# A change to a kernel

A Trainium2 kernel in raw Bass. Each change is traced through the code before it is run; then its result is given, and at the end why.

## The inputs

From the reference program:

~~~python
D_MODEL = 1024
BATCH = 1
SEQ = 512
DEPTH = 2
GRID_W = 64
CTX_LEN = 256
N_MIXERS = 4
RMS_EPS = 1e-6
D_FF = 4 * D_MODEL
GA_HEAD_DIM = 128
GA_N_HEADS = D_MODEL // GA_HEAD_DIM
GA_N_KV = 2
GA_GROUP = GA_N_HEADS // GA_N_KV
ROPE_THETA = 10000.0
Q_BLOCK = 128
HY_ORDER = 2
HY_SHORT = 3
HY_FILTER_HIDDEN = 64
HY_BANDS = 16
HY_EMB = 1 + 2 * HY_BANDS
HY_DECAY_SHORT = 0.3
HY_DECAY_LONG = 1.5
HY_TARGET = 1e-2
SSM_D_INNER = 2 * D_MODEL
SSM_HEAD_DIM = 64
SSM_N_HEADS = SSM_D_INNER // SSM_HEAD_DIM
SSM_GROUPS = 4
SSM_D_STATE = 128
SSM_CONV = 3
SSM_CHUNK = 128
SSM_GN = SSM_GROUPS * SSM_D_STATE
SSM_IN_DIM = 2 * SSM_D_INNER + 2 * SSM_GN + 2 * SSM_N_HEADS
NA_HEAD_DIM = 64
NA_N_HEADS = D_MODEL // NA_HEAD_DIM
NA_KH = 8
NA_KW = 16
kernel_name = 'hybrid_dit_interleaved_prefix_ctx'
~~~

The reference program's inputs, by name, type and shape:

~~~text
x: float32 [1, 512, 1024]
c: float32 [1, 1024]
ctx: float32 [1, 256, 1024]
c_ctx: float32 [1024]
ada_w: float32 [2, 1024, 6144]
ada_b: float32 [2, 6144]
norm_g: float32 [2, 4, 1024]
mlp_w1: float32 [2, 1024, 4096]
mlp_w2: float32 [2, 4096, 1024]
ga_w_in: float32 [1, 1024, 1536]
ga_q_gain: float32 [1, 128]
ga_k_gain: float32 [1, 128]
ga_w_out: float32 [1, 1024, 1024]
hy_w_in: float32 [1, 1024, 3072]
hy_conv_w: float32 [1, 3, 3072]
hy_conv_b: float32 [1, 3072]
hy_f_w1: float32 [1, 33, 64]
hy_f_b1: float32 [1, 64]
hy_f_w2: float32 [1, 64, 64]
hy_f_b2: float32 [1, 64]
hy_f_w3: float32 [1, 64, 4096]
hy_f_freq: float32 [1, 2, 64]
hy_skip: float32 [1, 2, 1024]
hy_w_out: float32 [1, 1024, 1024]
ssm_w_in: float32 [0, 1024, 5184]
ssm_conv_w: float32 [0, 3, 3072]
ssm_conv_b: float32 [0, 3072]
ssm_dt_bias: float32 [0, 2, 32]
ssm_a_log: float32 [0, 2, 32]
ssm_d: float32 [0, 32]
ssm_norm_g: float32 [0, 2048]
ssm_w_out: float32 [0, 2048, 1024]
na_w_in: float32 [0, 1024, 3072]
na_rpb: float32 [0, 16, 15, 31]
na_w_out: float32 [0, 1024, 1024]
~~~

## The kernel

This version passes the check below. Parts that the changes do not touch are left out, as marked.

~~~python
import math
from contextlib import ExitStack
import concourse.bass as bass
import concourse.mybir as mybir
import numpy as np
F32 = mybir.dt.float32
F32R = mybir.dt.float32r
ALU = mybir.AluOpType
ACT = mybir.ActivationFunctionType
AX = mybir.AxisListType
P = 128
D = 1024
KC = D // P
NT = 512
NC = 256
# ... lines 16 to 21 left out
QT = NT // P
EPS = 1e-6
FH = 64
NFEAT = 33
GRID_W = 64
QUARTERS = 4
QKV_ORDER = (0, 1, 2, 3, 8, 9, 4, 5, 6, 7, 10, 11)
# ... lines 29 to 44 left out
ADA_RING = 4
ADA_HEAD = 8
ADA_OUT = 24
ADA_ATT = 8
ADA_QUARTER = 16
ADA_ROWS = 80
C_G, C_AB, C_QG, C_KG = 0, 64, 160, 161
C_CW, C_CB, C_SK, C_F = 162, 234, 258, 274
NCOLS = 280
CE, CO, SE, SO, CEI, SEI = range(6)
# ... lines 55 to 58 left out
def build(nc, xT, ctxT, cT, cols, wpack, ahead, apack, fw1, fw2, fw3, featsT, decay, tables, consts, ropes, fdram, out):
    with ExitStack() as ctx:
        def sb(name, shape, dt=F32, stack=ctx):
            return stack.enter_context(nc.sbuf_tensor(name, shape, dt))
        def sem(name):
            return ctx.enter_context(nc.semaphore(name))
        raw = sb("raw", [P, 2, D])
        with ExitStack() as area:
            ablk = sb("ablk", [P, ADA_RING, 4, NT], F32, area)
        whi = sb("whi", [P, 4, D], F32R)
        wlo = sb("wlo", [P, 4, D], F32R)
        araw = sb("araw", [P, 2, D])
        x = sb("x", [P, KC, NT])
        hhi = sb("hhi", [P, KC, NT], F32R)
# ... lines 73 to 78 stand in the diff
        cs = sb("cs", [P, KC, 2])
        ce = sb("ce", [P, KC, 2])
        mods = sb("mods", [P, 96 + 16])
        gain = sb("gain", [P, 2, 4, KC])
# ... lines 83 to 92 left out
        tap2 = sb("tap2", [P, 2, NT])
        ident, ones = (cst[:, n, :] for n in range(2))
        y = S[:, 0:KC, :]
        with ExitStack() as area:
# ... lines 97 to 102 stand in the diff
            vhi = sb("vhi", [P, KT, NKV, HD], F32R, area)
            vlo = sb("vlo", [P, KT, NKV, HD], F32R, area)
            phi = sb("phi", [P, 2, KT, 2 * P], F32R, area)
            plo = sb("plo", [P, 2, KT, 2 * P], F32R, area)
        with ExitStack() as area:
# ... lines 108 to 110 left out
            ctxs = sb("ctxs", [P, KC, NC], F32, area)
# ... lines 112 to 124 left out
        AB = ctx.enter_context(nc.psum_tensor("bank01", [P, 2, NT], F32))
        B2 = ctx.enter_context(nc.psum_tensor("bank2", [P, NT], F32))
        B3 = ctx.enter_context(nc.psum_tensor("bank3", [P, NT], F32))
        SC = ctx.enter_context(nc.psum_tensor("bank45", [P, 2, NT], F32))
        SD = ctx.enter_context(nc.psum_tensor("bank67", [P, 2, NT], F32))
        SCD = (SC, SD)
        small_in = sem("small_in")
# ... lines 132 to 143 stand in the diff
        yacc_done = sem("yacc_done")
        yg_done = sem("yg_done")
        xsquare_done = sem("xsquare_done")
# ... lines 147 to 158 left out
        ahead_in = [sem(f"ahead_in{n}") for n in range(ADA_RING)]
        ahead_used = sem("ahead_used")
# ... lines 161 to 168 left out
        sin_arg = sem("sin_arg")
        sin_done = sem("sin_done")
        fmlp_done = sem("fmlp_done")
        thi_done = sem("thi_done")
        tlo_done = sem("tlo_done")
# ... lines 174 to 179 stand in the diff
        fdft_done = sem("fdft_done")
        fodd_done = sem("fodd_done")
        fout_done = sem("fout_done")
        xsq_done = sem("xsq_done")
        xss_done = sem("xss_done")
        csq_done = sem("csq_done")
        css_done = sem("css_done")
        sd_done = sem("sd_done")
# ... lines 188 to 190 left out
        ht_done = sem("ht_done")
        hhi_done = sem("hhi_done")
        h_done = sem("h_done")
# ... lines 194 to 238 left out
        own_act = sem("own_act")
        own_dve = sem("own_dve")
        own_pool = sem("own_pool")
# ... lines 242 to 249 stand in the diff
            if u in UNIT_Q:
                h = UNIT_Q.index(u)
                JOBS.append((u, AB[:, u % 2, :], NT, turn, False, ghi[:, h, :], glo[:, h, :]))
            elif u in UNIT_K:
# ... lines 254 to 259 left out
        def value_of(n):
            _, _, w, r, key, hi, lo = JOBS[n]
# ... lines 262 to 285 left out
        XH = [S[:, 4 + j % 4, :] for j in range(KC)]
# ... lines 287 to 290 left out
        UNIT_TAPS = (es[:, 1, :], tap2[:, 1, :])
# ... lines 292 to 298 left out
        NEXT_UNIT = (U_MLP0, U_HY, U_MLP1)
        FIRST_BANKS = (AB[:, 0, :], AB[:, 1, :], SC[:, 0, :])
        X_GROUPS = KC // 2
# ... lines 302 to 307 stand in the diff
            if k < 2:
                return araw[:, k, :]
            if early:
                return S[:, 4 + 2 * k:6 + 2 * k, :].rearrange("p a b -> p (a b)")
            return amore[:, k - 2, :]
        def gcol(l, n, j):
            return gain[:, l, n, j:j + 1]
        def shift(l, t, j, v=0):
            return mods[:, 96 * v + 48 * l + t + j:96 * v + 48 * l + t + j + 1]
        class Own:
            def __init__(self, eng, s):
                self.eng, self.s, self.n = eng, s, 0
            def __call__(self, ins):
                self.wait(self.mark(ins))
            def mark(self, ins):
                self.n += 1
                ins.then_inc(self.s, 1)
                return self.n
            def wait(self, n):
                self.eng.wait_ge(self.s, n)
        def complex_product(own, op, t, c, s, fp, fq):
# ... lines 329 to 331 left out
            n = own.mark(op(fp, s, fp, ALU.mult))
            own.wait(m)
            m = own.mark(op(fq, s, fq, ALU.mult))
            own.wait(n)
            last = op(c, c, fp, ALU.add)
# ... lines 337 to 392 stand in the diff
                    u0 += 1
                with sp.Fori(0, (u1 - u0) // 2) as i:
                    for s in range(2):
                        load_unit(u0 + 2 * i + s, s)
# ... lines 397 to 399 left out
            sp.wait_ge(job_lo, len(JOBS))
            def load_row(r, k, used=None, early=False):
                if used is not None:
                    sp.wait_ge(arow_done, used)
                sp.dma_start(arow_slot(k, early), apack[r]).then_inc(arow_in[k], 16)
            for r in range(ADA_ATT):
                load_row(r, r % ADA_RING, r - ADA_RING + 1 if r >= ADA_RING else None, True)
            for r in range(ADA_ATT, ADA_ATT + ADA_RING):
                if r == ADA_ATT + 2:
                    sp.wait_ge(olo_done, NQ // 2)
# ... lines 410 to 421 left out
            with sp.Fori(0, QUARTERS - 1) as q:
                load_quarter(q, ADA_QUARTER)
            load_quarter(QUARTERS - 1, ADA_ROWS - ADA_RING - ADA_OUT - (QUARTERS - 1) * ADA_QUARTER)
            load_units(U_HY + 5, UNITS)
            for i in range(X_GROUPS):
# ... lines 427 to 460 stand in the diff
                        continue
                    if key:
                        pool.wait_ge(job_qn, key_of(n))
# ... lines 464 to 472 left out
            def load_tables(third):
                if third:
                    pool.wait_ge(tlo_done, third + 1)
# ... lines 476 to 478 left out
            def y_sums(b):
                for j in range(1, KC - 1):
# ... lines 481 to 483 left out
                    nc.gpsimd.tensor_tensor(S[:, 11, :], S[:, 11, :], S[:, 10, :], ALU.add).then_inc(yacc_done, 1)
# ... lines 485 to 487 left out
            pool.wait_ge(arow_done, ADA_ROWS)
            def load_spectrum(m):
                o, c = STAGES[m // 2]
# ... lines 491 to 497 stand in the diff
                load_spectrum(m)
            y_sums(2)
            y_sums(3)
        @block.scalar
        def _(act):
            own = Own(act, own_act)
            A = nc.scalar.activation
            def prep(u, s, r):
                act.wait_ge(raw_in[r], (u - r) * 8 + 16)
                if not isinstance(u, int) or u >= 4:
                    act.wait_ge(unit_done, u - 3)
                A(whi[:, s, :], raw[:, r, :], ACT.Copy).then_inc(hi_done, 1)
            def operand_hi(k, hi, l, t, v, buf, js):
# ... lines 511 to 529 stand in the diff
                    act.wait_ge(gen_used, 2 * n + 1)
                A(hi[:, tt, :], FE[n % 2], ACT.Copy).then_inc(eo_hi, 1)
                act.wait_ge(gen_used, 2 * n + 2)
                A(hi[:, 4 + tt, :], FO[n % 2], ACT.Copy).then_inc(eo_hi, 1)
# ... lines 534 to 570 stand in the diff
                        act.wait_ge(job_qn, key_of(n))
                    else:
                        act.wait_ge(job_full, r + 1)
                    A(hi, S[:, 10 + r % 2, :] if r is not None else value_of(n), ACT.Copy).then_inc(job_hi, 1)
            prep(2, 2, 0)
            for t in range(QKV_UNITS + 2):
                if t < QKV_UNITS:
                    prep(t + AHEAD, (t + AHEAD) % 4, (t + AHEAD) % 2)
                if t == 1:
                    act.wait_ge(css_done, KC)
                    A(CRS, B2[:, 0:NC], ACT.Sqrt, scale=1.0 / D, bias=epst[:, 0:1]).then_inc(sd_done, 1)
                if t in CTX_STEPS:
                    operand_hi(1, chi, 0, 0, 1, [ctxs[:, j, :] for j in range(KC)], CTX_STEPS[t])
                for n, (_, ps, w, r, key, hi, lo) in jobs_of(t - 1):
                    act.wait_ge(job_ss, n + 1)
                    if key:
                        dst = root_of(n)
                    else:
                        h, w = UNIT_Q.index(t - 1), QT
                        dst = rq[:, h * QT:(h + 1) * QT]
                    A(dst, B2[:, 0:w], ACT.Sqrt, scale=1.0 / HD, bias=epst[:, 0:1]).then_inc(job_sd, 1)
                if t < QKV_UNITS:
                    act.wait_ge(unit_done, t + 1)
                if t in UNIT_V:
                    g = UNIT_V.index(t)
                    A(vt[:, g, :], SCORE[g], ACT.Copy).then_inc(evac_done, 1)
                for i, (n, (_, ps, w, r, key, hi, lo)) in enumerate(jobs_of(t)):
                    if n >= 2:
# ... lines 599 to 605 stand in the diff
                        h = UNIT_Q.index(t)
                        if h >= 3:
                            act.wait_ge(job_full, jobs_of(UNIT_Q[h - 3])[0][1][3] + 1)
                        ins = A(value_of(n), ps, ACT.Copy, scale=qg[:, 0:1])
# ... lines 610 to 614 left out
                if t - 1 in UNIT_V:
                    g = UNIT_V.index(t - 1)
                    act.wait_ge(vt_done, g + 1)
                    A(vhi[:, :, g, :].rearrange("p (a b) c -> p a b c", a=2),
                      AB[:, :, 0:3 * P].rearrange("p a (b c) -> p a b c", b=3), ACT.Copy).then_inc(vhi_done, 1)
            for n in range(NQ + 5):
                if n >= 6 and n % 2 == 0:
                    m = (n - 6) // 2
                    act.wait_ge(pv_done, m + 1)
                    A(hhi[:, m // 2, (m % 2) * 2 * P:(m % 2 + 1) * 2 * P], (B2, B3)[m % 2][:, 0:2 * P],
                      ACT.Copy).then_inc(ohi_done, 1)
# ... lines 626 to 671 left out
            def boundary(b):
# ... lines 673 to 676 left out
                for i in range(X_GROUPS):
                    act.wait_ge(x_done, X_GROUPS * b + i + 1)
                    at = slice(2 * i, 2 * i + 2)
# ... lines 680 to 804 left out
        def _(dve):
            own = Own(dve, own_dve)
            TT = nc.vector.tensor_tensor
            STT = nc.vector.scalar_tensor_tensor
            TS = nc.vector.tensor_scalar
            def prep(u, s, r):
                dve.wait_ge(hi_done, u + 1)
                TT(wlo[:, s, :], raw[:, r, :], f(whi[:, s, :]), ALU.subtract).then_inc(lo_done, 1)
# ... lines 813 to 816 left out
            def operand(k, src, buf, rs, gains, hi, lo, l, t, v, js):
                w = hi.shape[2]
                def lo_part(j):
                    dve.wait_ge(hhi_done, k * KC + j + 1)
                    STT(lo[:, j, :], buf[j], shift(l, t, j, v), f(hi[:, j, :]), ALU.add,
                        ALU.subtract).then_inc(h_done, 1)
                for j in js:
                    if k == 0 and j >= 4:
                        dve.wait_ge(h_done, j - 3)
                    STT(buf[j], src[:, j, :], gains[:, j:j + 1], rs[:, 0:w], ALU.mult,
                        ALU.mult).then_inc(ht_done, 1)
                    if j > js[0]:
                        lo_part(j - 1)
                lo_part(js[-1])
            def modulation(b):
                l = b // 4
                if b == 0:
                    dve.wait_ge(acol_done, 16)
                    acols = SC[:, 0, 0:32].rearrange("p (a v) -> p v a", v=2)
                    for v in range(2):
                        own(TT(mods[:, 96 * v:96 * v + 16], acols[:, v, :], col[:, C_AB:C_AB + 16], ALU.add))
                elif b in (1, 2):
                    a, a1 = ((16, 16 + ADA_ATT), (16 + ADA_ATT, 40))[b - 1]
                    dve.wait_ge(arow_done, a1 - 16)
                    own(TT(mods[:, a:a1], mods[:, a:a1], col[:, C_AB + a:C_AB + a1], ALU.add))
                def scaled(dst, m, g, v=0):
                    at = 96 * v + 48 * l + 8 * m
                    return STT(dst, mods[:, at:at + 8], 1.0, col[:, C_G + 8 * g:C_G + 8 * g + 8], ALU.add, ALU.mult)
                def gated(m, n):
                    at = 48 * l + 8 * m
                    g = C_G + 8 * (4 * l + n)
                    return TT(gain[:, l, n, :], mods[:, at:at + 8], col[:, g:g + 8], ALU.mult)
                if b == 0:
                    own(scaled(gainc[:, :], 1, 0, 1))
                    last = scaled(gain[:, 0, 0, :], 1, 0)
                elif b == 1:
                    last = gated(2, 1)
                elif b == 2:
                    last = scaled(gain[:, 0, 2, :], 4, 2)
                elif b == 3:
                    last = gated(5, 3)
                else:
                    own(scaled(gain[:, 1, 0, :], 1, 4))
                    own(gated(2, 1))
                    own(scaled(gain[:, 1, 2, :], 4, 6))
                    last = gated(5, 3)
                last.then_inc(mod_done, 1)
                dve.wait_ge(mod_done, b + 1)
            dve.wait_ge(silu_e, 1)
            own(nc.vector.tensor_scalar_add(ce[:, :, :], ce[:, :, :], 1.0))
            own(nc.vector.reciprocal(ce[:, :, :], ce[:, :, :]))
# ... lines 868 to 939 stand in the diff
            prep(2, 2, 0)
            for t in range(QKV_UNITS + 2):
                if t < QKV_UNITS:
                    prep(t + AHEAD, (t + AHEAD) % 4, (t + AHEAD) % 2)
# ... lines 944 to 947 left out
                for n, (u, ps, w, r, key, hi, lo) in turned_jobs(t):
# ... lines 949 to 959 left out
                    TT(full, value, araw[:, 0, 0:NT], ALU.mult).then_inc(job_cos, 1)
# ... lines 961 to 996 left out
            for n in range(NQ + 5):
# ... lines 998 to 1005 left out
                if 0 <= m < NQ:
                    dve.wait_ge(phi_done, m + 1)
                    at = slice((m % 2) * P, (m % 2 + 1) * P)
# ... lines 1009 to 1228 left out
        def _(pe):
            mm = nc.tensor.matmul
            def mm3(o, lh, ll, rh, rl, first, last):
                mm(o, lh, rh, start=first, stop=False)
                mm(o, lh, rl, start=False, stop=False)
                return mm(o, ll, rh, start=False, stop=last)
# ... lines 1235 to 1239 left out
            def unit(u, s, o, hi, lo, chunk_ready=None):
                unit_ready(u)
                for k in range(KC):
                    if chunk_ready:
                        chunk_ready(k)
# ... lines 1245 to 1260 stand in the diff
                    nc.tensor.transpose(SC[:, 0, 2 * i:2 * i + 2], aline[:, i * P:(i + 1) * P],
                                        cst[0:2, 0, 0:2]).then_inc(acol_done, 1)
# ... lines 1263 to 1313 stand in the diff
                if t in UNIT_Q:
                    unit(t, t % 4, AB[:, t % 2, :], hhi, hlo,
                         (lambda k: pe.wait_ge(h_done, k + 1)) if t == 0 else None).then_inc(unit_done, 1)
                    if t == 0:
                        pe.wait_ge(csq_done, 1)
                        pe.wait_ge(sd_done, 1)
                        for j in range(KC):
                            mm(B2[:, 0:NC], ones, CSQ[:, j, :], start=j == 0, stop=j == KC - 1).then_inc(css_done, 1)
# ... lines 1322 to 1328 stand in the diff
                         (lambda k: pe.wait_ge(h_done, KC + k + 1)) if first else None).then_inc(unit_done, 1)
                if t - 1 in UNIT_V:
                    g = UNIT_V.index(t - 1)
# ... lines 1332 to 1338 left out
                for n, (_, ps, w, r, key, hi, lo) in jobs_of(t - 1):
# ... lines 1340 to 1342 left out
                    else:
                        pe.wait_ge(sd_done, 2)
                    if key:
                        mm(B2[:, 0:w], ones, S[:, 4 + n % 2, 0:w], start=True, stop=True).then_inc(job_ss, 1)
# ... lines 1347 to 1533 left out
def shape_tables():
    f32 = np.float32
    side = np.where(np.arange(P) // (P // 4) % 2 == 0, -1.0, 1.0).astype(f32)[:, None]
    consts = np.stack([np.eye(P, dtype=f32), np.ones((P, P), f32)], axis=1)
# ... lines 1538 to 1555 left out
    even = np.pi * (2 * k + 1) * (2 * m) / 1024.0
    odd = np.pi * (2 * k + 1) * (2 * m + 1) / 1024.0
# ... lines 1558 to 1563 left out
def kernel(**inputs):
# ... lines 1565 to 1575 left out
    wpack = np.concatenate([win[list(QKV_ORDER)], units_of(a["ga_w_out"][0])] + mlp_units(0)
# ... lines 1577 to 1581 left out
    cols = np.zeros((P, NCOLS), f32)
    cols[:, C_G:C_G + 64] = chunks(a["norm_g"])
    cols[:, C_AB:C_AB + 96] = chunks(a["ada_b"])
    cols[:, C_QG:C_QG + 1] = chunks(a["ga_q_gain"])
    cols[:, C_KG:C_KG + 1] = chunks(a["ga_k_gain"])
    cols[:, C_CW:C_CW + 72] = chunks(a["hy_conv_w"])
# ... lines 1588 to 1602 stand in the diff
    nc = bacc.Bacc("TRN2", target_bir_lowering=False, num_devices=1)
    args = [nc.dram_tensor(f"in_{k}", v.shape, F32, kind="ExternalInput").ap() for k, v in arrays.items()]
    args.append(nc.dram_tensor("spectra", [8, P, 4, NT], F32, kind="Internal").ap())
    args.append(nc.dram_tensor("outT", [KC, P, NT], F32, kind="ExternalOutput").ap())
# ... lines 1607 to 1610 left out
~~~

## The check

Each version is built for the chip and then run in the instruction-level simulator with its race detector on. The run must end, and the outputs must be finite and agree with the reference within bounds. A version can fail by a data race, a semaphore race, a deadlock, NaN or inf, wrong values, a read of memory that it has not written, or a refusal by the build. The simulator fills memory that was never written with NaN and refuses most reads of bytes that still belong to an earlier tile. The race detector takes semaphore waits and drains, with what follows from them, as order. Queue order serves between TensorE's matmuls and transposes, except in the row-tile case below; on another engine it does not order a compute instruction's write after an earlier compute instruction's read, whatever the distance. It also counts as data races, when nothing orders them, two engines on one PSUM bank and 32-partition quadrant, reads included; two matmuls from different row tiles of one tiling mode into one bank and quadrant; and two Pool instructions in which different Q7 cores both read or both write the same 16 partitions, the cores being counted from each operand's start partition. A wait on an engine's compute instruction covers its earlier compute instructions. Most reads of SBUF or PSUM bytes last written under another tensor's name are refused, padding included.

## Change 1, to the kernel above

~~~diff
--- before.py
+++ after.py
@@ -73,6 +73,9 @@
         hlo = sb("hlo", [P, KC, NT], F32R)
         ghi = sb("ghi", [P, KC, NT], F32R)
         glo = sb("glo", [P, KC, NT], F32R)
+        with ExitStack() as area:
+            sb("below4", [P, 7 * NT], F32, area)
+            fh = sb("fh", [P, 2, NT], F32R, area)
         S = sb("scratch", [P, 12, NT])
         cst = sb("consts", [P, 2, P])
         col = sb("cols", [P, NCOLS])
@@ -97,6 +100,9 @@
             thi = sb("thi", [P, 6, NT], F32R, area)
             tlo = sb("tlo", [P, 6, NT], F32R, area)
             fs = sb("fs", [P, 12, NT], F32, area)
+        with ExitStack() as area:
+            sb("below5", [P, 12 * NT], F32, area)
+            fw = sb("fw", [P, 8, NT], F32R, area)
         with ExitStack() as area:
             khi = sb("khi", [P, NKV, NK], F32R, area)
             klo = sb("klo", [P, NKV, NK], F32R, area)
@@ -132,12 +138,13 @@
         x_in = sem("x_in")
         table_in = sem("table_in")
         w3_in = sem("w3_in")
+        const_in = sem("const_in")
         decay_in = [sem(f"decay_in{n}") for n in range(2)]
         ctx_in = sem("ctx_in")
         rope_in = sem("rope_in")
         table2_in = sem("table2_in")
         filt_in = sem("filt_in")
-        filt_out = sem("filt_out")
+        filt_out = [sem(f"filt_out{n}") for n in range(2)]
         raw_in = [sem(f"raw_in{n}") for n in range(2)]
         arow_in = [sem(f"arow_in{n}") for n in range(ADA_RING)]
         ysq_done = sem("ysq_done")
@@ -174,6 +181,12 @@
         gen_done = sem("gen_done")
         gen_used = sem("gen_used")
         w3_done = sem("w3_done")
+        w3_copy = sem("w3_copy")
+        w3_hi = sem("w3_hi")
+        w3_lo = sem("w3_lo")
+        fh_hi = sem("fh_hi")
+        fh_lo = sem("fh_lo")
+        xadd_done = sem("xadd_done")
         row0_done = sem("row0_done")
         eo_hi = sem("eo_hi")
         eo_lo = sem("eo_lo")
@@ -242,8 +255,9 @@
         block = ctx.enter_context(nc.Block())
         FPAIR = ((hhi, hlo), (ghi, glo))
         FE = (fs[:, 8, :], fs[:, 9, :])
-        FO = (fs[:, 10, :], S[:, 4, :])
-        DEC = (fs[:, 11, :], S[:, 9, :])
+        FO = (fs[:, 10, :], fs[:, 11, :])
+        DEC = (raw[:, :, :].rearrange("p a (b n) -> p (a b) n", b=2), ablk[:, 1, :, :])
+        XSQ = ablk[:, 3, :, :].rearrange("p (a b) n -> p a (b n)", a=2)
         GEN = (AB[:, 0, :], AB[:, 1, :], B2[:, :], B3[:, :])
         JOBS, turn = [], 0
         for u in range(QKV_UNITS):
@@ -302,6 +316,14 @@
         FCOL = {n: C_F + n for n in range(4)}
         def f(ap):
             return ap.bitcast(F32)
+        def decay_tile(n):
+            q, tt = divmod(n, 4)
+            return DEC[q // 2][:, tt, :]
+        def filter_weights(q, rows, tile=fs):
+            at = 4 * (q % 2) + q // 2
+            return tile[rows, at:at + 3:2, :]
+        FHI, FLO = fh[:, 0, :], fh[0:FH, 1, :]
+        UPPER, LOWER = slice(0, FH), slice(FH, P)
         aline = araw[0:2, :, :].rearrange("p a b -> p (a b)")
         crow = S[:, 6:8, :].rearrange("p a b -> p (a b)")
         def arow_slot(k, early=False):
@@ -337,56 +359,49 @@
             return m, last
         @block.sync
         def _(sp):
-            sp.dma_start(cst[:, :, :], consts).then_inc(small_in, 16)
-            sp.dma_start(col[:, :], cols).then_inc(small_in, 16)
-            sp.dma_start(cs[:, :, :], cT).then_inc(small_in, 16)
             sp.dma_start(S[0:NFEAT, 6, :], featsT).then_inc(small_in, 16)
             sp.dma_start(S[0:NFEAT, 10, 0:FH], fw1).then_inc(small_in, 16)
-            sp.dma_start(S[0:FH, 10, FH:2 * FH], fw2).then_inc(small_in, 16)
-            sp.dma_start(fs[0:FH, 0:8, :], fw3).then_inc(w3_in, 16)
+            sp.dma_start(cs[:, :, :], cT).then_inc(small_in, 16)
+            sp.dma_start(col[:, :], cols).then_inc(small_in, 16)
+            sp.dma_start(S[0:FH, 10, FH:FH + P], fw2).then_inc(small_in, 16)
             def load_head(b):
                 if b >= ADA_RING:
                     sp.wait_ge(ahead_used, b - ADA_RING + 1)
                 sp.dma_start(ablk[:, b % ADA_RING, :, :], ahead[b]).then_inc(ahead_in[b % ADA_RING], 16)
+            def load_decay(c):
+                sp.dma_start(DEC[c], decay[c].rearrange("t p n -> p t n")).then_inc(decay_in[c], 16)
             load_head(0)
             load_head(1)
+            load_head(2)
+            sp.dma_start(fs[UPPER, 0:8, :], fw3).then_inc(w3_in, 16)
+            sp.dma_start(fs[LOWER, 0:8, :], fw3).then_inc(w3_in, 16)
+            load_decay(0)
+            load_head(3)
+            for b in range(4, ADA_HEAD):
+                load_head(b)
+            sp.dma_start(cst[:, :, :], consts).then_inc(const_in, 16)
             sp.dma_start(S[:, 0:6, :], tables).then_inc(table_in, 16)
-            load_head(2)
-            load_head(3)
-            def load_decay(n):
-                q, tt = divmod(n, 4)
-                if n >= 2:
-                    sp.wait_ge(gen_used, 2 * n - 2)
-                sp.dma_start(DEC[n % 2], decay[q // 2, tt]).then_inc(decay_in[n % 2], 16)
+            sp.dma_start(x[:, :, :], xT).then_inc(x_in, 16)
+            sp.wait_ge(ahead_used, ADA_HEAD)
+            load_decay(1)
             def load_unit(u, s):
                 sp.wait_ge(hi_done, u - 1)
                 sp.wait_ge(lo_done, u - 1)
                 sp.dma_start(raw[:, s, :], wpack[u]).then_inc(raw_in[s], 16)
-            load_decay(0)
-            load_head(4)
-            load_head(5)
-            sp.wait_ge(sin_done, 2)
-            load_decay(1)
-            load_head(6)
-            load_head(7)
-            sp.dma_start(x[:, :, :], xT).then_inc(x_in, 16)
-            for q in range(5):
-                for ft in range(2):
-                    for n in (4 * q + 2 * ft + 2, 4 * q + 2 * ft + 3):
-                        if n < 16:
-                            load_decay(n)
-                    if q == 0:
-                        sp.dma_start(raw[:, ft, :], wpack[ft]).then_inc(raw_in[ft], 16)
-                    else:
-                        m = 2 * (q - 1) + ft
-                        if m == 5:
-                            sp.wait_ge(eo_lo, 32)
-                            sp.dma_start(ctxs[:, :, :], ctxT).then_inc(ctx_in, 16)
-                        if m == 7:
-                            load_unit(2, 0)
-                            load_unit(3, 1)
-                        sp.wait_ge(fout_done, 4 * m + 4)
-                        sp.dma_start(fdram[m], S[:, 0:4, :]).then_inc(filt_out, 16)
+            for m in range(8):
+                if m == 1:
+                    sp.wait_ge(gen_used, 16)
+                    for n in range(2):
+                        sp.dma_start(raw[:, n, :], wpack[n]).then_inc(raw_in[n], 16)
+                if m == 5:
+                    sp.wait_ge(eo_lo, 32)
+                    sp.dma_start(ctxs[:, :, :], ctxT).then_inc(ctx_in, 16)
+                if m == 6:
+                    load_unit(2, 0)
+                    load_unit(3, 1)
+                for n in range(2):
+                    sp.wait_ge(fout_done, 4 * m + 2 * n + 2)
+                    sp.dma_start(fdram[m][:, 2 * n:2 * n + 2, :], S[:, 2 * n:2 * n + 2, :]).then_inc(filt_out[n], 16)
             def load_units(u0, u1):
                 if u0 % 2:
                     load_unit(u0, 1)
@@ -427,34 +442,37 @@
                 sp.wait_ge(x_done, 3 * X_GROUPS + i + 1)
                 for j in (2 * i, 2 * i + 1):
                     sp.dma_start(out[j], x[:, j, :]).then_inc(x_out, 16)
-            sp.wait_ge(filt_out, 8 * 16)
+            for n in range(2):
+                sp.wait_ge(filt_out[n], 8 * 16)
             sp.wait_ge(x_out, KC * 16)
         @block.gpsimd
         def _(pool):
             nc.gpsimd.memset(epst[:, :], EPS).then_inc(eps_set, 1)
-            def x_squares(j):
-                dst = S[:, 6 + (j == 0), :]
-                ins = nc.gpsimd.tensor_tensor(dst, x[:, j, :], x[:, j, :], ALU.mult)
-                if j:
-                    own(ins)
-                    ins = nc.gpsimd.tensor_tensor(S[:, 7, :], S[:, 7, :], S[:, 6, :], ALU.add)
-                ins.then_inc(xsq_done, 1)
-                pool.wait_ge(xsq_done, j + 1)
-            own = Own(pool, own_pool)
+            TTP = nc.gpsimd.tensor_tensor
+            def filter_los(n):
+                q, tt = divmod(n, 4)
+                hi, lo = FPAIR[q % 2]
+                pool.wait_ge(eo_hi, 2 * n + 1)
+                TTP(lo[:, tt, :], FE[n % 2], f(hi[:, tt, :]), ALU.subtract).then_inc(eo_lo, 1)
+                pool.wait_ge(eo_hi, 2 * n + 2)
+                TTP(lo[:, 4 + tt, :], FO[n % 2], f(hi[:, 4 + tt, :]), ALU.subtract).then_inc(eo_lo, 1)
+            def x_add(i):
+                pool.wait_ge(xsq_done, i + 2)
+                if i:
+                    pool.wait_ge(xadd_done, i)
+                TTP(XSQ[:, 0, :], XSQ[:, 0, :], XSQ[:, 1, :], ALU.add).then_inc(xadd_done, 1)
+            for n in range(8):
+                filter_los(n)
             pool.wait_ge(acol_done, 16)
             pool.dma_start(araw[:, :, 0:NT], ropes).then_inc(rope_in, 16)
-            pool.wait_ge(x_in, 16)
-            pool.wait_ge(fmlp_done, 2)
-            for j in range(KC):
-                x_squares(j)
-            for m in (6, 7):
-                pool.wait_ge(fodd_done, 12 + 4 * (m - 5))
-                pool.wait_ge(filt_out, 16 * m)
-                for n, (a, b, op) in enumerate(((tap2[:, 0, :], S[:, 10, :], ALU.add),
-                                                (tap2[:, 0, :], S[:, 10, :], ALU.subtract),
-                                                (tap2[:, 1, :], S[:, 11, :], ALU.add),
-                                                (S[:, 11, :], tap2[:, 1, :], ALU.subtract))):
-                    nc.gpsimd.tensor_tensor(S[:, n, :], a, b, op).then_inc(fout_done, 1)
+            x_add(0)
+            for n in range(8, 16):
+                filter_los(n)
+                if n in (8, 9):
+                    x_add(n - 7)
+                if n == 9:
+                    pool.wait_ge(xadd_done, 3)
+                    TTP(XSQ[:, 0, 0:NT], XSQ[:, 0, 0:NT], XSQ[:, 0, NT:2 * NT], ALU.add).then_inc(xadd_done, 1)
             for t in range(QKV_UNITS + 2):
                 for n, (u, ps, w, r, key, hi, lo) in turned_jobs(t):
                     if r is None:
@@ -491,7 +509,8 @@
                 if m:
                     pool.wait_ge(filt_used, m)
                 else:
-                    pool.wait_ge(filt_out, 8 * 16)
+                    for n in range(2):
+                        pool.wait_ge(filt_out[n], 8 * 16)
                 pool.dma_start(araw[:, :, :].rearrange("p a (b n) -> p (a b) n", b=2),
                                fdram[2 * (2 * c + o) + m % 2]).then_inc(filt_in, 16)
             for m in range(8):
@@ -511,19 +530,25 @@
                 for j in js:
                     act.wait_ge(ht_done, k * KC + j + 1)
                     A(hi[:, j, :], buf[j], ACT.Identity, bias=shift(l, t, j, v)).then_inc(hhi_done, 1)
-            act.wait_ge(small_in, 96)
+            act.wait_ge(small_in, 80)
             A(ce[:, :, :], cs[:, :, :], ACT.Exp, scale=-1.0).then_inc(silu_e, 1)
-            for k in range(2):
-                act.wait_ge(sin_arg, k + 1)
-                A(S[0:FH, 7 + k, :], S[0:FH, 9, :], ACT.Sin).then_inc(sin_done, 1)
-                if k == 0:
-                    act.wait_ge(table_in, 16)
-                    A(thi[:, :, :], S[:, 0:6, :], ACT.Copy).then_inc(thi_done, 1)
+            act.wait_ge(sin_arg, 1)
+            A(S[0:FH, 7, :], S[0:FH, 9, :], ACT.Sin).then_inc(sin_done, 1)
+            act.wait_ge(sin_arg, 2)
+            A(S[:, 8, :], S[:, 9, :], ACT.Sin).then_inc(sin_done, 1)
+            act.wait_ge(sin_done, 2)
+            A(FHI, S[:, 8, :], ACT.Copy).then_inc(fh_hi, 1)
+            def weight_his(q):
+                act.wait_ge(w3_done, 2 * q + 2)
+                A(ghi[LOWER, 2 * q:2 * q + 2, :], filter_weights(q, LOWER), ACT.Copy).then_inc(w3_copy, 1)
+                A(filter_weights(q, UPPER, fw), filter_weights(q, UPPER), ACT.Copy).then_inc(w3_hi, 1)
             def filter_his(n):
                 q, tt = divmod(n, 4)
                 hi = FPAIR[q % 2][0]
+                if q == 1 and tt == 0:
+                    act.wait_ge(w3_lo, 4)
                 if q >= 2:
-                    act.wait_ge(fdft_done, 2 * (q - 1))
+                    act.wait_ge(fdft_done, 4 * (q - 1))
                 if tt == 0:
                     act.wait_ge(row0_done, q + 1)
                 else:
@@ -534,37 +559,76 @@
             def ada_line(c):
                 act.wait_ge(ahead_used, 2 * c + 2)
                 A(aline[:, c * NT:(c + 1) * NT], SCD[c // 2][0:2, c % 2, :], ACT.Copy).then_inc(aline_done, 1)
+            def filter_odd(m, n):
+                act.wait_ge(fdft_done, 2 * m + n + 1)
+                if m:
+                    act.wait_ge(fout_done, 4 * m - 2 + 2 * n)
+                A(S[:, 10 + n, :], SCD[n][:, 1, :], ACT.Copy).then_inc(fodd_done, 1)
             def filter_odds(m):
-                act.wait_ge(fdft_done, m + 1)
-                if m:
-                    act.wait_ge(fout_done, 4 * m)
-                A(S[:, 10, :], SC[:, 1, :], ACT.Copy).then_inc(fodd_done, 1)
-                A(S[:, 11, :], SD[:, 1, :], ACT.Copy).then_inc(fodd_done, 1)
-                if m >= 6:
-                    A(tap2[:, 0, :], SC[:, 0, :], ACT.Copy).then_inc(fodd_done, 1)
-                    A(tap2[:, 1, :], SD[:, 0, :], ACT.Copy).then_inc(fodd_done, 1)
-            for q in range(4):
-                for ft in range(2):
-                    filter_his(4 * q + 2 * ft)
-                    filter_his(4 * q + 2 * ft + 1)
-                    if q == 0:
-                        ada_line(2 * ft)
-                        ada_line(2 * ft + 1)
-                    else:
-                        filter_odds(2 * (q - 1) + ft)
+                filter_odd(m, 0)
+                filter_odd(m, 1)
+            def x_square(i):
+                if i >= 2:
+                    act.wait_ge(xadd_done, i - 1)
+                A(XSQ[:, min(i, 1), :], x[:, 2 * i:2 * i + 2, :].rearrange("p a n -> p (a n)"),
+                  ACT.Square).then_inc(xsq_done, 1)
+            def x_his(js):
+                operand_hi(0, hhi, 0, 0, 0, XH, js)
+            weight_his(0)
+            ada_line(0)
+            weight_his(1)
+            filter_his(0)
+            filter_his(1)
+            weight_his(2)
+            weight_his(3)
+            ada_line(1)
+            filter_his(2)
+            filter_his(3)
+            ada_line(2)
+            filter_his(4)
+            filter_his(5)
+            filter_his(6)
+            filter_his(7)
+            ada_line(3)
+            act.wait_ge(table_in, 16)
+            A(thi[:, :, :], S[:, 0:6, :], ACT.Copy).then_inc(thi_done, 1)
+            act.wait_ge(x_in, 16)
+            x_square(0)
+            x_square(1)
+            filter_odds(0)
+            x_square(2)
+            filter_odds(1)
+            filter_his(8)
+            x_square(3)
+            filter_his(9)
+            prep(0, 0, 0)
+            filter_odds(2)
+            prep(1, 1, 1)
+            filter_his(10)
+            filter_his(11)
+            filter_odds(3)
+            filter_his(12)
+            filter_his(13)
+            filter_odd(4, 0)
             act.wait_ge(eps_set, 1)
             act.wait_ge(xss_done, 1)
             A(S[:, 9, :], B2[:, :], ACT.Sqrt, scale=1.0 / D, bias=epst[:, 0:1]).then_inc(sd_done, 1)
-            act.wait_ge(fdft_done, 6)
-            operand_hi(0, hhi, 0, 0, 0, XH, range(2))
-            filter_odds(6)
-            operand_hi(0, hhi, 0, 0, 0, XH, range(2, KC))
-            prep(0, 0, 0)
-            prep(1, 1, 1)
+            filter_odd(4, 1)
+            filter_his(14)
+            filter_his(15)
+            filter_odds(5)
+            x_his(range(2))
+            filter_odd(6, 0)
+            x_his(range(2, 4))
+            filter_odd(6, 1)
+            x_his(range(4, 6))
+            filter_odd(7, 0)
+            x_his(range(6, 7))
+            filter_odd(7, 1)
+            x_his(range(7, KC))
             act.wait_ge(ctx_in, 16)
             act.wait_ge(gen_done, 32)
             A(CSQ, ctxs[:, :, :], ACT.Square).then_inc(csq_done, 1)
-            filter_odds(7)
             def value_his(t):
                 for n, (_, ps, w, r, key, hi, lo) in turned_jobs(t):
                     if r is None:
@@ -599,7 +663,8 @@
                         act.wait_ge(job_ss, n - 1)
                     A(S[:, 4 + n % 2, 0:w], ps, ACT.Square).then_inc(job_sq, 1)
                     if n == 0:
-                        act.wait_ge(filt_out, 8 * 16)
+                        for half in range(2):
+                            act.wait_ge(filt_out[half], 8 * 16)
                     if key:
                         ins = A(value_of(n), ps, ACT.Copy)
                     else:
@@ -868,72 +933,118 @@
             TT(ce[:, :, :], ce[:, :, :], cs[:, :, :], ALU.mult).then_inc(silu_done, 1)
             dve.wait_ge(silu_done, 1)
             nc.vector.tensor_scalar_mul(qg[:, :], col[:, C_QG:C_QG + 1], HD ** -0.5)
-            dve.wait_ge(w3_in, 16)
-            w3 = fs[0:FH, 0:8, :].rearrange("p (o d c) n -> p o d c n", o=2, d=2)
-            for o in range(2):
-                TT(w3[:, o, 0], w3[:, o, 0], w3[:, o, 1], ALU.add).then_inc(w3_done, 1)
-            for o in range(2):
-                dve.wait_ge(w3_done, o + 1)
-                STT(w3[:, o, 1], w3[:, o, 1], -2.0, w3[:, o, 0], ALU.mult, ALU.add).then_inc(w3_done, 1)
-            arg, turns = S[0:FH, 9, :], S[0:FH, 11, :]
-            for k in range(2):
+            def sine_argument(k, n):
+                arg, turns = S[0:n, 9, :], S[0:n, 11, :]
                 dve.wait_ge(fmlp_done, k + 1)
                 if k:
                     dve.wait_ge(sin_done, 1)
-                own(TS(arg, B2[0:FH, :], col[0:FH, FCOL[k]:FCOL[k] + 1], col[0:FH, FCOL[2 + k]:FCOL[2 + k] + 1],
+                own(TS(arg, B2[0:n, :], col[0:n, FCOL[k]:FCOL[k] + 1], col[0:n, FCOL[2 + k]:FCOL[2 + k] + 1],
                        ALU.add, ALU.mult))
                 own(TS(turns, arg, 1.0 / (2 * math.pi), MAGIC, ALU.mult, ALU.add))
                 own(nc.vector.tensor_scalar_add(turns, turns, -MAGIC))
                 for part in (TWO_PI_A, TWO_PI_B, TWO_PI_C):
                     own(STT(arg, turns, -part, arg, ALU.mult, ALU.add))
                 TS(arg, arg, 3.1415925, -3.1415925, ALU.min, ALU.max).then_inc(sin_arg, 1)
-            dve.wait_ge(thi_done, 1)
-            TT(tlo[:, :, :], S[:, 0:6, :], f(thi[:, :, :]), ALU.subtract).then_inc(tlo_done, 1)
-            dve.wait_ge(tlo_done, 1)
+            def weight_sums(q):
+                at = 4 * (q % 2) + q // 2
+                ahead_, behind = fs[:, at, :], fs[:, at + 2, :]
+                TT(ahead_, ahead_, behind, ALU.add).then_inc(w3_done, 1)
+                dve.wait_ge(w3_done, 2 * q + 1)
+                STT(behind, behind, -2.0, ahead_, ALU.mult, ALU.add).then_inc(w3_done, 1)
+            def weight_los(q):
+                dve.wait_ge(w3_copy, q + 1)
+                w = filter_weights(q, LOWER)
+                TT(filter_weights(q, LOWER, fw), w, f(ghi[LOWER, 2 * q:2 * q + 2, :]), ALU.subtract).then_inc(w3_lo, 1)
             def filter_tile(n):
                 tt = n % 4
-                dve.wait_ge(decay_in[n % 2], 16 * (n // 2 + 1))
+                if n in (0, 8):
+                    dve.wait_ge(decay_in[n // 8], 16)
                 for d, dst in enumerate((FE[n % 2], FO[n % 2])):
                     dve.wait_ge(gen_done, 2 * n + d + 1)
                     if n >= 2:
                         dve.wait_ge(eo_lo, 2 * n - 3 + d)
-                    TT(dst, GEN[(2 * n + d) % 4], DEC[n % 2], ALU.mult).then_inc(gen_used, 1)
+                    TT(dst, GEN[(2 * n + d) % 4], decay_tile(n), ALU.mult).then_inc(gen_used, 1)
                 if tt == 0:
                     dve.wait_ge(gen_used, 2 * n + 2)
                     e0 = FE[n % 2][0:1, :]
                     own(TT(e0, e0, FO[n % 2][0:1, :], ALU.add))
                     nc.vector.tensor_scalar_mul(e0, e0, 0.5).then_inc(row0_done, 1)
                     dve.wait_ge(row0_done, n // 4 + 1)
-            def filter_los(n):
-                q, tt = divmod(n, 4)
-                hi, lo = FPAIR[q % 2]
-                dve.wait_ge(eo_hi, 2 * n + 1)
-                TT(lo[:, tt, :], FE[n % 2], f(hi[:, tt, :]), ALU.subtract).then_inc(eo_lo, 1)
-                dve.wait_ge(eo_hi, 2 * n + 2)
-                TT(lo[:, 4 + tt, :], FO[n % 2], f(hi[:, 4 + tt, :]), ALU.subtract).then_inc(eo_lo, 1)
+            def filter_out(m, n):
+                dve.wait_ge(fodd_done, 2 * m + n + 1)
+                if m:
+                    dve.wait_ge(filt_out[n], 16 * m)
+                even, odd = SCD[n][:, 0, :], S[:, 10 + n, :]
+                TT(S[:, 2 * n, :], even, odd, ALU.add).then_inc(fout_done, 1)
+                first, second = (odd, even) if n else (even, odd)
+                TT(S[:, 2 * n + 1, :], first, second, ALU.subtract).then_inc(fout_done, 1)
             def filter_outs(m):
-                dve.wait_ge(fodd_done, 2 * m + 2)
-                if m:
-                    dve.wait_ge(filt_out, 16 * m)
-                TT(S[:, 0, :], SC[:, 0, :], S[:, 10, :], ALU.add).then_inc(fout_done, 1)
-                TT(S[:, 1, :], SC[:, 0, :], S[:, 10, :], ALU.subtract).then_inc(fout_done, 1)
-                TT(S[:, 2, :], SD[:, 0, :], S[:, 11, :], ALU.add).then_inc(fout_done, 1)
-                TT(S[:, 3, :], S[:, 11, :], SD[:, 0, :], ALU.subtract).then_inc(fout_done, 1)
-            for q in range(4):
-                for ft in range(2):
-                    n = 4 * q + 2 * ft
-                    filter_tile(n)
-                    filter_tile(n + 1)
-                    filter_los(n)
-                    filter_los(n + 1)
-                    if n == 2:
-                        modulation(0)
-                    if q:
-                        filter_outs(2 * (q - 1) + ft)
+                filter_out(m, 0)
+                filter_out(m, 1)
+            def x_scaled(*js):
+                for j in js:
+                    if j >= 4:
+                        dve.wait_ge(h_done, j - 3)
+                    STT(XH[j], x[:, j, :], gcol(0, 0, j), S[:, 9, :], ALU.mult, ALU.mult).then_inc(ht_done, 1)
+            def x_lo(*js):
+                for j in js:
+                    dve.wait_ge(hhi_done, j + 1)
+                    STT(hlo[:, j, :], XH[j], shift(0, 0, j), f(hhi[:, j, :]), ALU.add, ALU.subtract).then_inc(h_done, 1)
+            sine_argument(0, FH)
+            sine_argument(1, P)
+            dve.wait_ge(w3_in, 32)
+            weight_sums(0)
+            weight_sums(1)
+            dve.wait_ge(fh_hi, 1)
+            TT(FLO, S[UPPER, 8, :], S[UPPER, 7, :], ALU.subtract).then_inc(fh_lo, 1)
+            weight_los(0)
+            weight_los(1)
+            weight_sums(2)
+            weight_sums(3)
+            filter_tile(0)
+            filter_tile(1)
+            weight_los(2)
+            weight_los(3)
+            for n in range(2, 8):
+                filter_tile(n)
+            dve.wait_ge(thi_done, 1)
+            TT(tlo[:, :, :], S[:, 0:6, :], f(thi[:, :, :]), ALU.subtract).then_inc(tlo_done, 1)
+            dve.wait_ge(tlo_done, 1)
+            modulation(0)
+            filter_outs(0)
+            filter_outs(1)
+            filter_tile(8)
+            filter_tile(9)
+            prep(0, 0, 0)
+            filter_outs(2)
+            filter_tile(10)
+            filter_tile(11)
+            prep(1, 1, 1)
+            filter_outs(3)
+            filter_tile(12)
+            filter_tile(13)
+            filter_outs(4)
+            filter_tile(14)
+            filter_tile(15)
             inverse_root(0, S[:, 9, :], NT)
-            operand(0, x, XH, S[:, 9, :], gain[:, 0, 0, :], hhi, hlo, 0, 0, 0, range(KC))
-            prep(0, 0, 0)
-            prep(1, 1, 1)
+            filter_out(5, 0)
+            x_scaled(0, 1)
+            filter_out(5, 1)
+            x_scaled(2, 3)
+            x_lo(0, 1)
+            filter_out(6, 0)
+            x_scaled(4)
+            x_lo(2)
+            filter_out(6, 1)
+            x_scaled(5)
+            x_lo(3)
+            x_scaled(6)
+            x_lo(4)
+            filter_out(7, 0)
+            x_scaled(7)
+            x_lo(5)
+            filter_out(7, 1)
+            x_lo(6, 7)
             def value_lo(n, full, hi, lo):
                 dve.wait_ge(job_hi, n + 1)
                 TT(lo, full, f(hi), ALU.subtract).then_inc(job_lo, 1)
@@ -1245,16 +1356,16 @@
                     w = slice(k * P, (k + 1) * P)
                     ins = mm3(o, whi[:, s, w], wlo[:, s, w], hi[:, k, :], lo[:, k, :], k == 0, k == KC - 1)
                 return ins
-            pe.wait_ge(small_in, 96)
+            pe.wait_ge(small_in, 80)
             mm(B2[0:FH, :], S[0:NFEAT, 10, 0:FH], S[0:NFEAT, 6, :], start=True, stop=True).then_inc(fmlp_done, 1)
-            def ada_block(c):
-                for b in (2 * c, 2 * c + 1):
-                    pe.wait_ge(ahead_in[b % ADA_RING], 16 * (b // ADA_RING + 1))
-                    for i in range(4):
-                        k = 4 * (b % 2) + i
-                        ins = mm(SCD[c // 2][0:2, c % 2, :], ce[:, k, :], ablk[:, b % ADA_RING, i, :],
-                                 start=k == 0, stop=k == KC - 1)
-                    ins.then_inc(ahead_used, 1)
+            def ada_block(b):
+                c = b // 2
+                pe.wait_ge(ahead_in[b % ADA_RING], 16 * (b // ADA_RING + 1))
+                for i in range(4):
+                    k = 4 * (b % 2) + i
+                    ins = mm(SCD[c // 2][0:2, c % 2, :], ce[:, k, :], ablk[:, b % ADA_RING, i, :],
+                             start=k == 0, stop=k == KC - 1)
+                ins.then_inc(ahead_used, 1)
             def ada_columns(c):
                 pe.wait_ge(aline_done, c + 1)
                 for i in range(4 * c, 4 * c + 4):
@@ -1263,51 +1374,70 @@
             pe.wait_ge(silu_done, 1)
             ada_block(0)
             pe.wait_ge(sin_done, 1)
-            mm(B2[0:FH, :], S[0:FH, 10, FH:2 * FH], S[0:FH, 7, :], start=True, stop=True).then_inc(fmlp_done, 1)
+            mm(B2[:, :], S[0:FH, 10, FH:FH + P], S[0:FH, 7, :], start=True, stop=True).then_inc(fmlp_done, 1)
             ada_block(1)
-            pe.wait_ge(sin_done, 2)
-            pe.wait_ge(w3_in, 16)
-            pe.wait_ge(w3_done, 4)
+            ada_block(2)
             def filter_tile(n):
                 q, tt = divmod(n, 4)
+                if n == 0:
+                    pe.wait_ge(sin_arg, 2)
+                    pe.wait_ge(fh_lo, 1)
+                if tt == 0:
+                    pe.wait_ge(w3_hi, q + 1)
+                    pe.wait_ge(w3_lo, q + 1)
+                w = slice(tt * P, (tt + 1) * P)
                 for d in range(2):
                     i = 2 * n + d
                     if i >= 4:
                         pe.wait_ge(gen_used, i - 3)
-                    mm(GEN[i % 4], S[0:FH, 8, tt * P:(tt + 1) * P], fs[0:FH, (2 * (q % 2) + d) * 2 + q // 2, :],
-                       start=True, stop=True).then_inc(gen_done, 1)
+                    if i == 30:
+                        pe.wait_ge(sd_done, 1)
+                    mm(GEN[i % 4], FHI[:, w], filter_weights(q, slice(0, P), fw)[:, d, :], start=True, stop=False)
+                    mm(GEN[i % 4], FLO[:, w], filter_weights(q, UPPER, fw)[:, d, :], start=False,
+                       stop=True).then_inc(gen_done, 1)
             def filter_dft(m):
                 q, ft = divmod(m, 2)
                 hi, lo = FPAIR[q % 2]
                 pe.wait_ge(eo_lo, 8 * q + 8)
-                pe.wait_ge(tlo_done, 1)
-                if m == 7:
-                    pe.wait_ge(fodd_done, 16)
-                elif m:
-                    pe.wait_ge(fout_done, 4 * m)
-                else:
+                if m == 0:
+                    pe.wait_ge(tlo_done, 1)
                     pe.wait_ge(mod_done, 1)
-                for kind, bank in ((CE, SC[:, 0, :]), (CO, SC[:, 1, :]), (SE, SD[:, 0, :]), (SO, SD[:, 1, :])):
-                    at = (4 if kind in (SE, SO) else 0) + (2 if kind in (CO, SO) else 0)
-                    for kt in range(2):
-                        w = slice(kt * 256 + ft * P, kt * 256 + (ft + 1) * P)
-                        ins = mm3(bank, thi[:, kind, w], tlo[:, kind, w], hi[:, at + kt, :],
-                                  lo[:, at + kt, :], kt == 0, kt == 1)
-                ins.then_inc(fdft_done, 1)
-            for q in range(4):
-                for ft in range(2):
-                    filter_tile(4 * q + 2 * ft)
-                    filter_tile(4 * q + 2 * ft + 1)
-                    if q == 0:
-                        ada_block(2 + ft)
-                    if q == 0 and ft == 1:
-                        for c in range(4):
-                            ada_columns(c)
-                    if q:
-                        filter_dft(2 * (q - 1) + ft)
-            pe.wait_ge(gen_used, 32)
-            pe.wait_ge(xsq_done, KC)
-            mm(B2[:, :], ones, S[:, 7, :], start=True, stop=True).then_inc(xss_done, 1)
+                for n, pair in enumerate(((CE, CO), (SE, SO))):
+                    if m == 4 and n:
+                        pe.wait_ge(gen_used, 27)
+                        pe.wait_ge(xadd_done, 4)
+                        mm(B2[:, :], ones, XSQ[:, 0, 0:NT], start=True, stop=True).then_inc(xss_done, 1)
+                    if m:
+                        pe.wait_ge(fout_done, 4 * m - 2 + 2 * n)
+                    for i, kind in enumerate(pair):
+                        at = 4 * n + 2 * i
+                        for kt in range(2):
+                            w = slice(kt * 256 + ft * P, kt * 256 + (ft + 1) * P)
+                            ins = mm3(SCD[n][:, i, :], thi[:, kind, w], tlo[:, kind, w], hi[:, at + kt, :],
+                                      lo[:, at + kt, :], kt == 0, kt == 1)
+                    ins.then_inc(fdft_done, 1)
+            filter_tile(0)
+            filter_tile(1)
+            ada_block(3)
+            filter_tile(2)
+            filter_tile(3)
+            ada_block(4)
+            ada_block(5)
+            filter_tile(4)
+            filter_tile(5)
+            ada_block(6)
+            filter_tile(6)
+            filter_tile(7)
+            ada_block(7)
+            pe.wait_ge(const_in, 16)
+            for c in range(4):
+                ada_columns(c)
+            filter_dft(0)
+            filter_dft(1)
+            for m in range(2, 6):
+                filter_tile(2 * m + 4)
+                filter_tile(2 * m + 5)
+                filter_dft(m)
             filter_dft(6)
             filter_dft(7)
             for t in range(QKV_UNITS + 2):
@@ -1322,7 +1452,7 @@
                 elif t < QKV_UNITS:
                     first = t == UNIT_K[0]
                     if first:
-                        pe.wait_ge(fodd_done, 20)
+                        pe.wait_ge(fout_done, 32)
                     ps = SCD[(UNIT_K if t in UNIT_K else UNIT_V).index(t)]
                     unit(t, t % 4, ps[:, 0, :], hhi, hlo)
                     unit(t, t % 4, ps[:, 1, 0:NC], chi, clo,
@@ -1588,15 +1718,16 @@
     cols[:, C_CB:C_CB + 24] = chunks(a["hy_conv_b"])
     cols[:, C_SK:C_SK + 16] = chunks(a["hy_skip"])
     cols[0:FH, C_F] = a["hy_f_b1"][0]
-    cols[0:FH, C_F + 1] = a["hy_f_b2"][0]
-    cols[0:FH, C_F + 2:C_F + 4] = a["hy_f_freq"][0].T
+    cols[:, C_F + 1] = np.tile(a["hy_f_b2"][0], 2)
+    cols[0:FH, C_F + 2] = a["hy_f_freq"][0][0]
+    cols[:, C_F + 3] = np.tile(a["hy_f_freq"][0][1], 2)
     consts, ropes, feats, window, tables = shape_tables()
     cT = np.stack([a["c"][0], a["c_ctx"]], axis=-1).reshape(KC, P, 2).transpose(1, 0, 2)
     arrays = {
         "xT": a["x"][0].T.reshape(KC, P, NT).transpose(1, 0, 2),
         "ctxT": a["ctx"][0].T.reshape(KC, P, NC).transpose(1, 0, 2),
         "cT": cT, "cols": cols, "wpack": wpack, "ahead": head, "apack": apack,
-        "fw1": a["hy_f_w1"][0], "fw2": a["hy_f_w2"][0], "fw3": a["hy_f_w3"][0].reshape(FH, 8, NT),
+        "fw1": a["hy_f_w1"][0], "fw2": np.tile(a["hy_f_w2"][0], (1, 2)), "fw3": a["hy_f_w3"][0].reshape(FH, 8, NT),
         "featsT": feats, "decay": window, "tables": tables, "consts": consts, "ropes": ropes,
     }
     arrays = {k: np.ascontiguousarray(v) for k, v in arrays.items()}
~~~

### Trace

1. The hunks, in order.
- Allocation: `below4` of 7*NT and `fh` [P,2,NT] F32R in a closed area, directly before `S`.
- Allocation: `below5` of 12*NT and `fw` [P,8,NT] F32R in a closed area, after the area of `thi`, `tlo`, `fs`.
- Semaphores: `const_in`, `filt_out` as a pair, `w3_copy`, `w3_hi`, `w3_lo`, `fh_hi`, `fh_lo`, `xadd_done`.
- Aliases: `FO` on fs 10 and 11, `DEC` on `raw` and ablk slot 1, `XSQ` on ablk slot 3.
- Helpers: `decay_tile`, `filter_weights`, `FHI`, `FLO`, `UPPER`, `LOWER`.
- sync: new load order, fw3 loaded into both halves, two stores per m.
- gpsimd: low parts of the filter tiles, square sums in XSQ.
- `load_spectrum` waits on both `filt_out` semaphores.
- scalar: `small_in` 80, second Sin on 128 partitions, hi splits, odds per half, x squares; the n==0 job waits on both stores.
- vector: sine arguments, weight sums and lows, `FLO`, tiles, outs, interleaved operand work.
- tensor: `ada_block(b)`, split filter matmuls, `filter_dft` in two halves, fout wait 32.
- host: columns and fw2 duplicated to 128.

2. Where do `fh` and `fw` lie? The areas close before the next allocation, as with `ablk` before `whi`. `below4` therefore starts at the byte where `S` starts. It takes 7*512*4 = 14336 bytes per partition. `fh[:,0,:]` has the bytes of `S[:,7,:]`, and `fh[:,1,:]` those of `S[:,8,:]`. `thi` and `tlo` take 12*NT, so `fw` has the bytes of `fs[:,0:8,:]`. Both `fh` and `fw` lie inside existing footprints, so space does not grow.

3. Small loads. Five DMAs increment `small_in`: feats, fw1, cT, cols, fw2, that is 80. ACT and PE wait for 80, the full count. `cst` has `const_in`, waited for before `ada_columns(0)`, the first printed user of `cst`. This closes.

4. The MLP. PE writes `B2[0:FH]`, `fmlp_done` 1. DVE writes the argument in `S[0:64,9]`, `sin_arg` 1. ACT writes `S[0:FH,7,:]` under the name of `S`, `sin_done` 1. PE reads `S[0:FH,7,:]` and writes all 128 rows of B2, with fw2 doubled to 128 columns. DVE `sine_argument(1, P)` waits for `fmlp_done` 2 and `sin_done` 1 and writes `S[:,9,:]`. ACT waits for `sin_arg` 2 and writes `S[:,8,:]` on 128 partitions. Names agree so far, and the doubled columns of `cols` feed rows 64 to 127.

5. The split of the hidden layer. ACT waits for `sin_done` 2 and runs `A(FHI, S[:, 8, :], ACT.Copy).then_inc(fh_hi, 1)`. That read is of S bytes written as S. The write puts the rounded value into the bytes of slot 7, now under the name `fh`. PE's earlier read of slot 7 is ordered before it through `fmlp_done` 2 and `sin_arg` 2.

6. The low part. DVE waits for `fh_hi` 1, then runs `TT(FLO, S[UPPER, 8, :], S[UPPER, 7, :], ALU.subtract)`. Who last wrote `S[0:64,7,:]`? The first Sin wrote it as `S`, but step 5 has since overwritten all of slot 7 as `fh`, and the wait makes that overwrite certain. Does another instruction write slot 7 under the name `S` in between? Between the two, ACT goes on to `weight_his`, which writes `ghi` and `fw`. PE writes PSUM. The sync queue writes `S[:,0:6,:]`, which ends before slot 7. The new Pool block does not write it. The arithmetic would be right, since the bytes are FHI's, but the check refuses this read of bytes last written under another tensor's name. The wait fixes the order on every schedule, so the read is refused each time.

7. Does the weight split have the same fault? `A(filter_weights(q, UPPER, fw), filter_weights(q, UPPER))` reads fs and writes fw in place. `weight_los` reads fs on LOWER, last written by `weight_sums` as fs, and `f(ghi[LOWER, ...])` under its own name. For q = 0 the slots are 0, 2; q = 1: 4, 6; q = 2: 1, 3; q = 3: 5, 7; these are disjoint. PE reads `fw` after `w3_hi` and `w3_lo` reach q+1. The names are kept here, through the name of the writer, which step 6 does not do.

8. Could something fail before step 6? Both SBUF inputs of that TT start at partition 0, and those of `weight_los` at 64, so quadrants agree. In `weight_sums`, DVE has waited for `w3_in` 32, both loads in full. ada blocks 0 to 2 have their own `ahead_in` semaphores and write SC banks 4 and 5; B2 holds the MLP outputs, apart from these. PE's overwrite of B2 for the second layer follows `sin_done` 1, thus DVE's read. DVE reaches the TT without waiting for anything later: `fh_hi` comes from ACT after `sin_arg` 2, and `weight_sums(0)` and `(1)` stand before it. No cycle.

9. The filter tiles. PE for n = 0 waits for `fh_lo` 1 and writes GEN[0]=AB0 with K=128 and then FLO with K=64 accumulating; both start at row 0. For i = 4 it waits for `gen_used` 1. At i = 30 the bank is GEN[2]=B2, held by `sd_done` 1 after the x statistic is read. ACT's Sqrt for that waits for `xss_done`, issued in `filter_dft(4)` before `filter_tile(14)`. No cycle there.

10. Decay. `DEC[0]` is `raw`, DMA waited for with 16 at n = 0; wpack goes to `raw` only after `gen_used` 16, when tiles 0 to 7 have been used. `DEC[1]` is loaded after `ahead_used` 8, when ablk is free. XSQ at ablk slot 3 is written by ACT after `thi_done`'s place and after `ada_line(3)`, which waits for `ahead_used` 8. `whi` slot 0 from prep(0) covers half of ablk slot 0, not slot 1 or 3.

11. Stores. `filter_out(m,n)` waits for `filt_out[n]` at 16*m. Sync issues store m of half n after `fout_done` 4m+2n+2, and the next increment of the same semaphore depends on later outs that wait for this one, so each semaphore has one DMA in flight. The last total is 8*16 for each. `tlo_done` precedes the first write of `S[:,0,:]`. This closes.

12. Weighing. The only fault found is the read of `S[UPPER, 7, :]` in step 6, certain on every schedule and met early, before the first filter tile. No data race or deadlock was found ahead of it. The forecast is a refusal of that read, as bytes that belong to `fh`.

Verdict before the run: it reads memory that it has not written, or goes out of bounds (chance of passing: 9 in 100).

### Result

The version read memory that it had not written, or went out of bounds.

~~~text
RuntimeError: Attempt to read data for sbuf tensor scratch (id: 18) accessed memory that's potentially conflicting with
  - fh (line 62, 
~~~

## Trying a fix

Step 6 found this fault. The message's scratch (id: 18) is `S`, read as `S[UPPER, 7, :]`, and fh is the name that `FHI` wrote there. Line 62 is the return in helper `sb`, which makes both tensors. The message is cut after it.

~~~diff
--- before.py
+++ after.py
@@ -997,5 +997,5 @@
             weight_sums(1)
             dve.wait_ge(fh_hi, 1)
-            TT(FLO, S[UPPER, 8, :], S[UPPER, 7, :], ALU.subtract).then_inc(fh_lo, 1)
+            TT(FLO, S[UPPER, 8, :], f(FHI[UPPER, :]), ALU.subtract).then_inc(fh_lo, 1)
             weight_los(0)
             weight_los(1)
~~~

The subtraction now reads the rounded value under `fh`, the name that wrote it, through the F32 view that the other low parts use. The wait for `fh_hi` still orders the read, and `S[UPPER, 8, :]` still belongs to `S`. Bytes, space and semaphore counts stay the same. The remaining risk is a later fault that the early stop hid, in the interleaved filter tiles or in left-out lines that reuse these areas; the printed waits there appear to close. Chance of passing: 83 in 100.

The patched version passed the check.

The run confirms that the read of slot 7 was the refused one and that no second fault stood behind it in the simulator (the patched version was not run on a chip). The patch only quiets the check: `f(FHI[UPPER, :])` names the same address, partitions and 32-bit values, and the program does the same as before. It adds no order and gives up no part of the change.

## Why change 1 failed

The deciding rule is the check's: most reads of bytes last written under another tensor's name are refused, this one on VectorE among them, however well they are ordered. Before the change these bytes had only the name `S` in the printed filter lines, with no `fh` laid over them. By the code, a chip would read the rounded high part, ordered by `fh_hi`, and get the intended low part (not run): only the checker objects.

The trace in hindsight. The forecast of the trace was right. Step 6 decided it, with the layout from step 2 and the copy from step 5, and these hold. Recounted: 14336 bytes for `below4`, 80 on `small_in`, weight slots 0, 2; 4, 6; 1, 3; 5, 7, and i = 30 in bank `B2`. The patched version differs from the failing one only in that operand, so in the simulator its pass also bears out the closings of steps 7 to 11. The trace named no second fault, and its finding rested on no left-out line.

To carry over. When a change lays a new tensor over part of an existing one, list for each overlapped slot the name of its last writer, and check that every later read, including residuals taken against a rounded copy, uses that name.
